# A change to a kernel

A Trainium2 kernel in Tile. Each change is traced through the code before it is run; then its result is given, and at the end why.

## The inputs

From the reference program:

~~~python
D_MODEL = 1024
BATCH = 1
SEQ = 1024
DEPTH = 1
DEC_BATCH = 8
DEC_SEQ = 1
PAST_LEN = 8192
PAGE_SIZE = 128
N_META = 16
D_MIX = D_MODEL
HG_WIDTH = D_MIX // 2
HG_HEAD_DIM = 128
HG_HEADS = HG_WIDTH // HG_HEAD_DIM
HG_CHUNK = 64
SSM_WIDTH = D_MIX - HG_WIDTH
SSM_HEAD_DIM = 64
SSM_HEADS = SSM_WIDTH // SSM_HEAD_DIM
SSM_GROUPS = 2
SSM_STATE = 128
SSM_CHUNK = 128
CONV_WIDTH = 4
CONV_DIM = SSM_WIDTH + 2 * SSM_GROUPS * SSM_STATE
D_FF = 2816
D_IN_PROJ = 4 * HG_WIDTH + SSM_WIDTH + CONV_DIM + SSM_HEADS
SPLITS = (HG_WIDTH, 2 * HG_WIDTH, 3 * HG_WIDTH, 4 * HG_WIDTH,
          4 * HG_WIDTH + SSM_WIDTH, 4 * HG_WIDTH + SSM_WIDTH + CONV_DIM)
EPS = 1e-6
kernel_name = 'hymba_hgrn2_mamba2_macaron_step'
_drawn_inputs = setup_inputs
def setup_inputs(seed: int = 0) -> dict:
    key = jax.random.key(seed)
    ks = jax.random.split(key, 32)
    f32 = jnp.float32
    def nrm(k, shape, scale):
        return scale * jax.random.normal(k, shape, f32)
    L = DEPTH
    dt0 = jnp.exp(jax.random.uniform(ks[20], (L, SSM_HEADS), f32, math.log(1e-3), math.log(1e-1)))
    return {
        'x_prompt': nrm(ks[0], (BATCH, SEQ, D_MODEL), 1.0),
        'x_sample': nrm(ks[1], (DEC_BATCH, DEC_SEQ, D_MODEL), 1.0),
        'state_hgrn': nrm(ks[2], (L, DEC_BATCH, HG_HEADS, HG_HEAD_DIM, HG_HEAD_DIM), 0.3),
        'state_ssm': nrm(ks[3], (L, DEC_BATCH, SSM_HEADS, SSM_HEAD_DIM, SSM_STATE), 0.1),
        'state_conv': nrm(ks[4], (L, DEC_BATCH, CONV_WIDTH - 1, CONV_DIM), 1.0),
        'meta_tokens': nrm(ks[5], (N_META, D_MODEL), 1.0),
        'lb_logits': nrm(ks[6], (L + 1, HG_WIDTH), 0.5),
        'norm_ffn1': 1.0 + nrm(ks[7], (L, D_MODEL), 0.02),
        'w_ffn1_gate': nrm(ks[8], (L, D_MODEL, D_FF), D_MODEL ** -0.5),
        'w_ffn1_up': nrm(ks[9], (L, D_MODEL, D_FF), D_MODEL ** -0.5),
        'w_ffn1_down': nrm(ks[10], (L, D_FF, D_MODEL), D_FF ** -0.5),
        'norm_mix': 1.0 + nrm(ks[11], (L, D_MODEL), 0.02),
        'w_in': nrm(ks[12], (L, D_MODEL, D_IN_PROJ), D_MODEL ** -0.5),
        'hg_norm': 1.0 + nrm(ks[13], (L, HG_WIDTH), 0.02),
        'conv_w': nrm(ks[14], (L, CONV_WIDTH, CONV_DIM), CONV_WIDTH ** -0.5),
        'conv_b': nrm(ks[15], (L, CONV_DIM), 0.01),
        'dt_bias': dt0 + jnp.log(-jnp.expm1(-dt0)),
        'a_log': jnp.log(jax.random.uniform(ks[21], (L, SSM_HEADS), f32, 1.0, 16.0)),
        'd_skip': 1.0 + nrm(ks[16], (L, SSM_HEADS), 0.1),
        'ssm_norm': 1.0 + nrm(ks[17], (L, SSM_WIDTH), 0.02),
        'w_out': nrm(ks[18], (L, D_MIX, D_MODEL), D_MIX ** -0.5),
        'norm_ffn2': 1.0 + nrm(ks[19], (L, D_MODEL), 0.02),
        'w_ffn2_gate': nrm(ks[22], (L, D_MODEL, D_FF), D_MODEL ** -0.5),
        'w_ffn2_up': nrm(ks[23], (L, D_MODEL, D_FF), D_MODEL ** -0.5),
        'w_ffn2_down': nrm(ks[24], (L, D_FF, D_MODEL), D_FF ** -0.5),
        'norm_final': 1.0 + nrm(ks[25], (D_MODEL,), 0.02),
    }
def setup_inputs(seed=0):
    import zlib
    import numpy as np
    out = dict(_drawn_inputs(seed))
    spreads = {}
    factors = {'norm_ffn1': 4.262,
     'hg_norm': 8.0,
     'conv_b': 4.043,
     'ssm_norm': 5.452,
     'norm_ffn2': 8.0,
     'norm_final': 2.804}
    for name, (base, spread) in spreads.items():
        noise = np.random.default_rng([zlib.crc32(name.encode()), seed]).standard_normal(out[name].shape)
        drawn = base * np.exp(spread * noise) if base else spread * noise
        out[name] = __import__('jax').numpy.asarray(drawn.astype(out[name].dtype))
    for name, factor in factors.items():
        out[name] = (out[name] * factor).astype(out[name].dtype)
    return out
~~~

## The kernel

This version passes the check below. Parts that the changes do not touch are left out, as marked.

~~~python
import math
from contextlib import ExitStack
import concourse.bass as bass
import concourse.tile as tile
from concourse import mybir
from concourse.masks import make_identity
from concourse._compat import with_exitstack
F32 = mybir.dt.float32
F32R = mybir.dt.float32r
U8 = mybir.dt.uint8
AF = mybir.ActivationFunctionType
ALU = mybir.AluOpType
# ... lines 13 to 15 left out
D = 1024
KT = D // P
NM = 16
SEQ = 1024
# ... lines 20 to 24 left out
Q = T // 4
# ... lines 26 to 37 left out
    def __init__(self, K, tag="s"):
        self.K = K
# ... lines 40 to 55 left out
class Core:
# ... lines 57 to 73 left out
        self.T, self.Q = n, n // 4
    def banks(self, n):
# ... lines 76 to 83 left out
        c, ps = self.junk
# ... lines 85 to 98 left out
    def psum2(self):
        assert self.pairs
        return self.acc.tile([P, 2, 512], F32, tag="acc", name=self.uid("acc"))
# ... lines 102 to 123 left out
    def split(self, src, hi, lo):
        self.nc.scalar.copy(hi, src)
        self.nc.vector.tensor_sub(lo, src, hi.bitcast(F32))
    def mm3(self, ps, whi, wlo, xhi, xlo, first, last, more=False):
        mm = self.nc.tensor.matmul
        mm(ps, whi, xhi, start=first, stop=False, skip_group_check=more)
        mm(ps, whi, xlo, start=False, stop=False, skip_group_check=more)
        mm(ps, wlo, xhi, start=False, stop=last, skip_group_check=more)
    def rstd(self, out, ps, w, after=None):
# ... lines 133 to 140 left out
        nc.scalar.activation(q, ps, AF.Ln, bias=self.eps)
# ... lines 142 to 147 left out
def rstd_wide(K, v, r, after, load=True):
# ... lines 149 to 152 left out
    with K.tc.issue_after(after.ins):
# ... lines 154 to 159 left out
        for vp, rp in parts:
            nc.vector.tensor_mul(vp, vp, rp)
            nc.vector.scalar_tensor_tensor(vp, vp, -1.0, rp, ALU.mult, ALU.mult)
            nc.vector.scalar_tensor_tensor(rp, vp, 3.0 * 2.0 ** (-2.0 / 3.0), rp, ALU.add, ALU.mult)
class Norm:
    def __init__(self, K, h, spread=None):
        self.K, self.h, self.spread = K, h, spread
# ... lines 167 to 173 left out
    def add(self, k, q):
        K = self.K
        hs = self.h[k][:, q * self.K.Q : q * self.K.Q + self.K.Q]
        if q not in self.sq:
            self.sq[q] = K.t(self.K.Q)
            self.an = K.nc.scalar.activation(self.sq[q], hs, AF.Square)
        else:
            t = K.t(self.K.Q)
            self.an = K.nc.scalar.activation(t, hs, AF.Square)
            K.nc.gpsimd.tensor_add(self.sq[q], self.sq[q], t)
    def begin(self, q, table=True):
        K = self.K
        if not self.spread and q // 2 not in self.rt:
            self.rt[q // 2] = K.t(2 * self.K.Q)
        ps = K.psm()
# ... lines 189 to 195 left out
    def begin_half(self, half):
        K = self.K
        nc = K.nc
        ps = [K.psm()[:, :self.K.Q] for i in range(2)]
# ... lines 200 to 204 left out
        def newton():
            nc.vector.scalar_tensor_tensor(l, r, -1.0, r, ALU.mult, ALU.mult)
            for i in range(2):
                li = l[:, i * self.K.Q : i * self.K.Q + self.K.Q]
                nc.vector.scalar_tensor_tensor(li, ps[i], EPS, li, ALU.add, ALU.mult)
            out = self.spread.tile()[:, half * 2 * self.K.Q : half * 2 * self.K.Q + 2 * self.K.Q]
            nc.vector.scalar_tensor_tensor(out, l, 3.0 * 2.0 ** (-2.0 / 3.0), r, ALU.add, ALU.mult)
# ... lines 212 to 214 left out
        self.K = K
# ... lines 216 to 224 left out
def new_x(K):
    K.xhi, K.xlo = ([K.slot("u", T, F32R) for k in range(KT)] for i in range(2))
def plain_x(K, norm, wcol, q):
    cs = slice(q * K.Q, q * K.Q + K.Q)
    xn = {}
    def job(k):
        if k < KT:
            xn[k] = K.t(K.Q)
            K.nc.vector.scalar_tensor_tensor(xn[k], norm.h[k][:, cs], wcol[:, k : k + 1], norm.r(q), ALU.mult, ALU.mult)
# ... lines 234 to 236 left out
    return [lambda k=k: job(k) for k in range(KT + 1)]
ORDER = (1, 6, 2, 5, 7, 3, 4)
class Blocks:
    def __init__(self, K, half):
        self.K, self.half = K, half
# ... lines 242 to 245 left out
    def scaled(self, h, wcol, ps, ks=range(4)):
# ... lines 247 to 252 left out
    def sum_(self, p):
        x, y = {5: (7, 1), 6: (3, 5), 7: (3, 7), 4: (2, 6)}[p]
        x, y = self.b[x], self.b[y]
        t = self.b[p] if p == 7 else self.new(p)
        self.K.nc.vector.tensor_sub(t, x, y)
# ... lines 258 to 266 left out
def proj(K, wh, wl, evac, chunks=CHUNKS):
    for c0, w in chunks:
        ps = K.psum()[:, :w]
        for k in range(KT):
            K.mm3(ps, wh[k], wl[k], K.xhi[k][:, c0 : c0 + w], K.xlo[k][:, c0 : c0 + w], k == 0, k == KT - 1)
# ... lines 272 to 276 left out
class Fill:
    def __init__(self, K, units):
        self.K = K
        self.units = units
        self.done = set()
        self.jobs, self.period, self.n = [], 1, 0
        self.steps = self.run()
    def run(self):
        K = self.K
# ... lines 286 to 288 left out
        for i, (name, _, begin, seq) in enumerate(self.units):
# ... lines 290 to 292 left out
            for u, (c0, w) in seq:
                wh, wl = weights[u]
                ps = K.psum()[:, :w]
                for k in range(KT):
                    K.mm3(ps, wh[k], wl[k], K.xhi[k][:, c0 : c0 + w], K.xlo[k][:, c0 : c0 + w], k == 0, k == KT - 1)
                    if k == KT - 1:
# ... lines 299 to 301 left out
    def __call__(self, n):
        for _ in range(n):
            next(self.steps, None)
            self.n += 1
            if self.jobs and self.n % self.period == 0:
                self.jobs.pop(0)()
# ... lines 308 to 310 left out
class Steps:
    def __init__(self):
        self.steps = []
        self.at = {}
    def before(self, i, fn):
        self.at.setdefault(max(i, 0), []).append(fn)
    def add(self, mm, post=None):
        self.steps.append((mm, post))
    def run(self):
        for i, (mm, post) in enumerate(self.steps):
            for fn in self.at.pop(i, ()):
                fn()
            mm()
            if post:
                post()
        for i in sorted(self.at):
            for fn in self.at[i]:
                fn()
class Left:
    def __init__(self, K, srcs, n):
        self.K, self.n = K, n
        self.srcs = dict(zip((1, 7, 4, 2), srcs))
# ... lines 333 to 336 left out
    def sum_(self, p, over=None):
        x, y, op = {5: (7, 4, ALU.add), 6: (5, 1, ALU.subtract), 7: (1, 7, ALU.subtract), 3: (2, 6, ALU.subtract)}[p]
        if over:
            self.raw[p] = self.raw[over]
        if p not in self.raw:
            self.raw[p] = self.K.raw(self.n * P)
        self.K.nc.vector.tensor_tensor(self.raw[p], self.raw[x], self.raw[y], op)
# ... lines 344 to 349 left out
    def split(self, p):
        self.hi(p)
        self.lo(p)
    def plan(self, S, s0, late, sums, order=ORDER, at=range(0, 14, 2), sat=None):
        his = [i - 4 + late for i in at]
        for ps, ds, fn in (
            ((1, 7, 4, 2), (-10, -10, -9, -9) if sums == 2 else (-11, -11, -10, -10), self.load),
            ((5, 6, 7, 3), sat or [d + sums for d in (-7, -7, -6, -4 if sums == 2 else -5)], self.sum_),
            (order, his, self.hi),
            (order, [d + 1 for d in his], self.lo),
        ):
            for p, d in zip(ps, ds):
                S.before(s0 + d, lambda p=p, fn=fn: fn(p))
def product(K, ps, w, op, n, first, last, more=False):
    for k in range(n):
        ks = slice(k * K.Q, k * K.Q + K.Q)
        wh, wl = (w[:, o + k * P : o + k * P + P] for o in (0, 512))
        K.mm3(ps, wh, wl, op[0][:, ks], op[1][:, ks], first and k == 0, last and k == n - 1, more)
class Unit:
    def __init__(self, K, w, ops, n, post):
        self.K, self.w, self.ops, self.n, self.post = K, w, ops, n, post
        self.ps = {}
    def bank(self, p, cs, mis):
        b = {2: 1, 3: 5, 4: 7}.get(p, p)
        if (b, cs) not in self.ps:
            K = self.K
            if len(cs) == 2:
                self.ps[b, cs] = K.psum2()[:, :, :self.K.Q]
# ... lines 378 to 380 left out
    def step(self, S, p, c, cs, mis=False):
        def mm():
            new = p in (1, 6, 5, 7)
            b = self.bank(p, cs, mis)
            product(self.K, b[:, cs.index(c)], self.w[p], self.ops[c][p], self.n, new, True, not new)
        S.add(mm, (lambda: self.post(p, slice(cs[0], cs[-1] + 1), self.bank(p, cs, mis))) if c == cs[-1] else None)
# ... lines 387 to 392 left out
class Inner:
    def __init__(self, K, ops, q):
        self.K, self.ops, self.q = K, ops, q
# ... lines 396 to 400 left out
        K, nc = self.K, self.K.nc
# ... lines 402 to 425 left out
        self.w, self.ps = {}, {}
# ... lines 427 to 430 left out
    def differences(self):
# ... lines 432 to 444 left out
    def product(self, p):
        K = self.K
        b = {6: 1, 7: 1, 4: 1, 3: 5}.get(p, p)
        new = b == p
        if new:
            self.ps[b] = K.psm()[:, : K.Q]
        i, o = {1: (0, 0), 2: (0, 256), 5: (1, 0), 6: (1, 256), 7: (2, 0), 3: (2, 256), 4: (3, 0)}[p]
        w, (hi, lo) = self.w[i], self.op[p]
        for k in range(2):
            wh, wl = (w[:, x + k * P : x + k * P + P] for x in (o, 512 + o))
            ks = slice(k * K.Q, k * K.Q + K.Q)
            K.mm3(self.ps[b], wh, wl, hi[:, ks], lo[:, ks], new and k == 0, k == 1, not new)
    def post(self, p):
        nc = self.K.nc
        z, v, x, y = self.z, self.v, self.out(0), self.out(1)
        ps = self.ps[{6: 1, 7: 1, 4: 1, 3: 5}.get(p, p)]
        def add(t, *terms):
            for u in terms:
                nc.vector.tensor_add(t, u, t)
        if p in (1, 7):
            nc.scalar.copy(z, ps)
        elif p == 6:
            nc.scalar.copy(v, ps)
        elif p == 5:
            add(y[:, 1], ps)
        elif p == 2:
            add(x[:, 0], ps, z)
        elif p == 3:
            add(x[:, 1], ps, v)
            add(y[:, 1], z)
        else:
            add(y[:, 0], ps)
def weight_tiles(K, wg, wu, f):
    fs = slice(f * P, f * P + P)
    return Left(K, [wg[:, 0:4, fs], wu[:, 0:4, fs], wu[:, 4:8, fs], wg[:, 4:8, fs]], 4)
def pair(K, S, wg, wu, f, ops, spread, hid, late_r, first=None):
    nc = K.nc
    s0 = len(S.steps)
    tm = {}
    left = weight_tiles(K, wg, wu, f)
    def temp(n, cs):
        n = {"g1": "x", "u0": "v"}.get(n, n) if f else n
        if n not in tm:
            tm[n] = halves(K.t(2 * K.Q))
        return tm[n][:, cs]
    def times_r(n, i, cs, src=None):
        t = temp(n, cs)
        nc.vector.tensor_mul(t, t if src is None else src, spread.lanes(i, cs))
        return t
    def post(p, cs, b):
        if p == 1:
            nc.scalar.copy(temp("z", cs), b)
        elif p == 6:
            nc.vector.tensor_add(temp("v", cs), b, temp("z", cs))
        elif p == 2 and f == 0:
            nc.scalar.copy(temp("g0", cs), b)
        elif p == 2:
            t = times_r("g0", 0, cs, b)
            nc.scalar.activation(t, t, AF.Silu)
        elif p == 5:
            nc.vector.tensor_add(temp("x", cs), b, temp("v", cs))
        elif p == 7:
            nc.vector.tensor_add(temp("u1", cs), b, temp("x", cs))
        elif p == 3:
            nc.vector.tensor_add(temp("g1", cs), b, temp("v", cs))
            if f == 0:
                return
            silu(1, cs)
            times_r("u1", 1, cs)
        else:
            nc.vector.tensor_add(temp("u0", cs), b, temp("v", cs))
            if f == 0:
                return
            times_r("u0", 0, cs)
            for n in range(2):
                product_(n, cs)
# ... lines 521 to 523 left out
    def product_(n, cs):
        if "h" not in tm:
            tm["h"] = True
            hid.append(K.slot("s", K.T))
        nc.vector.tensor_mul(halves(hid[0][:, n * 2 * K.Q : n * 2 * K.Q + 2 * K.Q])[:, cs], temp(f"g{n}", cs), temp(f"u{n}", cs))
    if not first:
        if f == 1:
            left.plan(S, s0, 1, 3, ORDER, (-1, 2, 2, 6, 8, 10, 12), (-2, -1, 1, 2))
        else:
            left.plan(S, s0, 0, 0)
        Unit(K, left.w, [o.op for o in ops], 4, post).both(S)
        return
    late = {}
    def post_first(p, cs, b):
        if p == 5:
            late[cs.start] = b
        else:
            post(p, cs, b)
            if p == 6:
                post(5, cs, late[cs.start])
    order = first(S, left)
    unit = Unit(K, left.w, [o.op for o in ops], 4, post_first)
    for b in order.split():
        c = "oe".index(b[0])
        unit.step(S, int(b[1]), c, (c,), True)
# ... lines 549 to 565 stand in the diff
    lefts = [weight_tiles(K, wg, wu, 2 * i + x) for x in range(2)]
    tm, hid, banks = [{}, {}], [[], []], {}
    def temp(x, n):
        n = {"g0": "z", "g1": "x", "u0": "v", "u1": "w"}.get(n, n)
        if n not in tm[x]:
            tm[x][n] = halves(K.t(2 * K.Q))
        return tm[x][n]
    def times_r(x, n, src=None):
        t = temp(x, n)
        nc.vector.tensor_mul(t, t if src is None else src, spread.lanes(int(n[1]), slice(0, 2)))
        return t
    def step(x, p, c):
        b = 5 if p == 5 else 1
        if (x, b) not in banks:
# ... lines 580 to 597 stand in the diff
        if c in "NM":
            inner = inners[c]
            if n == "+":
                if "tmp" not in inners:
                    inners["tmp"] = K.slot("u", K.T)
                p, t = {"N": (2, "z"), "M": (3, "x")}[c]
                inner.begin(lefts[0].raw[p], lefts[1].raw[p], inners["tmp"], lambda x: temp(x, t))
                inner.sums()
            elif n == "-":
                inner.differences()
            else:
                {"h": inner.hi, "l": inner.lo}[n[0]](int(n[1]))
            return
        if c == "S":
# ... lines 612 to 618 stand in the diff
            t = times_r(x, f"g{p}")
            nc.scalar.activation(t, t, AF.Silu)
        elif c == "p":
            if not hid[x]:
                hid[x].append(K.slot("s", K.T))
            nc.vector.tensor_mul(halves(hid[x][0][:, p * 2 * K.Q : p * 2 * K.Q + 2 * K.Q]), temp(x, f"g{p}"), temp(x, f"u{p}"))
        elif c == "s":
# ... lines 626 to 645 stand in the diff
    " P00 s00 r00 k4 P10 s10 r10 P20 s20 r20",
    1: "P01 s01 P11 s11 P21 s21 r01 r11 r21",
    2: "P30 s30 P4 s40 s41 P31 s31 wh01 wl01 oC7 wh07 oL7 wl07",
    3: "r30 r40 r41 r31 oc3 ol3",
    4: "wh02 wl02 wh04 wl04 oc1 ol1",
    5: "T0 sT0 vT0 dt0 T1 wh11 wl11 sT1 vT1",
    6: "T2 oc2 ol2 sT2 vT2 wh17 wl17",
    7: "q0 T3 sT3 vT3 oS5",
    8: "q1 T4 sT4 vT4 wh12 wl12 wh14 wl14",
# ... lines 655 to 670 left out
    30: "a2", 31: "a4", 32: "a0 a1", 33: "a3 a5 ec7", 34: "el7", 35: "b0", 36: "b1", 37: "b2", 41: "b4", 42: "b3 ec4", 43: "el4", 44: "b5",
}
def plain_tiles(K, S, wg, wu, x, ops, spread, columns1, columns, hid):
    nc = K.nc
    lefts = []
    for f in range(2):
        lefts.append(weight_tiles(K, wg, wu, f))
    tm = {}
    banks = {}
    def temp(f, n):
        if (f, n) not in tm:
            tm[f, n] = halves(K.t(2 * K.Q))
        return tm[f, n]
    def times_r(f, n):
        t = temp(f, n)
        nc.vector.tensor_mul(t, t, spread.lanes(int(n[1]), slice(0, 2)))
# ... lines 687 to 690 left out
    def product_(f, n):
        if not hid[f]:
            hid[f].append(K.slot("s", K.T))
        nc.vector.tensor_mul(halves(hid[f][0][:, n * 2 * K.Q : n * 2 * K.Q + 2 * K.Q]), temp(f, f"g{n}"), temp(f, f"u{n}"))
    LATE = (silu, 0), (silu, 1), (times_r, "u0"), (product_, 0), (times_r, "u1"), (product_, 1)
    turned = {}
    def do(name):
        c, n = name[0], name[1:]
        if c in "oe":
            b, p = ops["oe".index(c)], int(n[-1])
            if n[0] == "S":
                b.sum_(p)
            else:
                {"c": b.cast, "l": b.low}[n[0].lower()](p, -p if n[0] in "CL" else None)
        elif c == "w":
# ... lines 706 to 710 left out
        elif c == "x":
            i = int(n[0])
            x.load((i, slice(int(n[1]) * 512, int(n[1]) * 512 + 512) if len(n) > 1 else slice(0, D)))
        elif c == "P":
            turned[n] = x.place(int(n[0]), int(n[1:] or 0))
        elif c == "T":
            turned["T" + n] = x.turn(int(n))
        elif c in "srv":
# ... lines 719 to 722 left out
            elif n[0] == "T":
# ... lines 724 to 726 left out
        elif c == "q":
            x.square(int(n))
        elif c == "k":
            K.keep_clock(int(n))
        elif c in "ab":
            fn, *args = LATE[int(n)]
            fn("ab".index(c), *args)
        else:
            {"tbl": lambda: nc.scalar.preload_act_table_set("sqrt_and_others"), "col1": columns1, "col": columns, "dt0": lambda: x.store(0), "dt1": lambda: x.store(1), "norm": x.rms, "diag": x.diagonal, "tsilu": lambda: nc.scalar.preload_act_table_set("silu_and_others")}.get(name, lambda: x.spread_r(int(n)))()
    s0 = len(S.steps)
    for i, names in PLAN1.items():
        for name in names.split():
            if i < 0:
                do(name)
            else:
                S.before(s0 + i, lambda name=name: do(name))
    for f, q, m, b in STEPS1:
        p = {("g", 0): 1, ("u", 0): 7, ("u", 1): 4, ("g", 1): 2}[m, b]
        key = {(0, 0): 1, (0, 1): 2, (1, 0): -7, (1, 1): 3}[q % 2, b]
        def mm(f=f, q=q, m=m, b=b, p=p, key=key):
            if b == 0:
                banks[f, q, m] = K.psum()[:, : K.Q]
            if (f, q) == (0, 0):
                for k in range(4):
                    nc.tensor.matmul(banks[f, q, m], lefts[f].raw[p][:, k * P : k * P + P], ops[0].b[key][:, k * K.Q : k * K.Q + K.Q], start=b == 0 and k == 0, stop=b == 1 and k == 3)
                return
            product(K, banks[f, q, m], lefts[f].w[p], ops[q // 2].op[key], 4, b == 0, b == 1)
        def post(f=f, q=q, m=m):
            nc.scalar.copy(temp(f, f"{m}{q % 2}")[:, q // 2], banks[f, q, m])
        S.add(mm, post if b else None)
FP = DFF // P // 2
DORDER = (1, 5, 6, 7, 3, 4, 2)
GROUPS = [(0, 4), (4, 4), (8, 3)]
class Hidden:
    def __init__(self, K):
# ... lines 762 to 780 stand in the diff
        def load(g, c):
            i, n = GROUPS[g]
            op[c][g] = K.slot("u", n * self.K.Q, F32R), K.slot("u", n * self.K.Q, F32R)
            K.nc.sync.dma_start(op[c][g][1].bitcast(F32), self.d[p][:, c, i : i + n].rearrange("p n t -> p (n t)"))
        def hi(g, c):
            hi, lo = op[c][g]
            K.nc.scalar.copy(hi, lo.bitcast(F32))
        def lo(g, c):
            hi, lo = op[c][g]
            K.nc.vector.tensor_sub(lo, lo.bitcast(F32), hi.bitcast(F32))
        for (g, c), l, s in zip([(g, c) for g in range(3) for c in range(2)], *at):
# ... lines 792 to 795 left out
def down(K, S, wdv, hidden, src, h, after):
    nc = K.nc
    s0 = len(S.steps)
    hs = []
    sums, w = {}, {}
    def tiles(j):
        for _ in range(2):
            h.append(K.slot("s", K.T))
            hs.append(h[-1].rearrange("p (c n t) -> p c n t", c=2, n=2))
    def residual(o, at):
        box = []
        def load():
            box.append(K.slot("u", K.T))
            nc.sync.dma_start(box[0], src(o))
        S.before(at - 8, load)
        S.before(at, lambda: nc.vector.tensor_add(h[o], h[o], box[0]))
    for o in range(KT):
        residual(o, s0 + 74 + 5 * o)
    def pieces(p, j, g, b, tag, late=0):
        i0, n = GROUPS[g]
        raw = {}
        def load(a):
            i, o = {11: (0, 0), 12: (1, 0), 21: (0, 1), 22: (1, 1)}[a]
            raw[a] = K.raw(n * P)
            nc.sync.dma_start(raw[a].rearrange("p (k c) -> p k c", k=n), wdv[:, 2 * i0 + i : 2 * (i0 + n) : 2, (2 * j + o) * P : (2 * j + o) * P + P])
        def val(x):
            return raw[x] if x in raw else sums[j, g]
        def sum_(x, y, op):
            if p == 5:
                if (j % 2, g) == (0, 0):
                    sums["slots"] = [K.slot("u", 1024) for _ in range(3)]
                sums[j, g] = sums["slots"][g][:, j % 2 * 512 : j % 2 * 512 + n * P]
            nc.vector.tensor_tensor(raw[22] if p == 7 else sums[j, g], val(x), val(y), op)
        def hi():
            src = val({1: 11, 7: 22, 4: 22, 2: 12}.get(p, 0))
            w[p, j, g] = K.ws() if tag is None else K.slot(tag, 1024, F32R)
            nc.scalar.copy(w[p, j, g][:, : n * P], src)
            box.append(src)
        def lo():
            t = w[p, j, g]
            nc.vector.tensor_sub(t[:, 512 : 512 + n * P], box[0], t[:, : n * P].bitcast(F32))
        box = []
# ... lines 838 to 845 stand in the diff
        product(K, ps, w[p, j, g], op[c][g], GROUPS[g][1], g == 0, g == 2)
    def post(p, j, cs, b):
        if p == 1:
# ... lines 849 to 859 stand in the diff
                    then(2 * j + i, 2 * c + n)
    for a, p in enumerate(DORDER):
        b = s0 + 24 * a
        if a == 0:
# ... lines 864 to 869 stand in the diff
                box = []
                for g in range(3):
                    pieces(p, j, g, b + 6 * j + 2 * g, None, (4, 3, 2, 1)[3 * j + g] if a == 0 and 3 * j + g < 4 else 0)
                    for c in range(2):
                        def mm(p=p, j=j, g=g, c=c, op=op, box=box):
                            if not box:
                                box.append(K.psum2()[:, :, :K.Q])
                            matmuls(p, j, g, c, op, box[0][:, c])
                        S.add(mm, (lambda p=p, j=j, box=box: post(p, j, slice(0, 2), box[0])) if (g, c) == (2, 1) else None)
        else:
            S.before(b, lambda: K.banks(1))
            then = after(S, h, b - 48 + 24, b + 12, b + 24)
            for j in range(KT // 2):
                for g in range(3):
                    pieces(p, j, g, b + 3 * j + g, None if j < 2 else "u", (0, 0, 1, 2, 3, 4)[3 * j + g] if j < 2 else 0)
            for c in range(2):
                for j in range(KT // 2):
                    box = []
                    for g in range(3):
                        def mm(p=p, j=j, g=g, c=c, op=op, box=box):
                            if not box:
                                box.append((K.psum() if c or j else K.psm())[:, :K.Q])
                            matmuls(p, j, g, c, op, box[0])
                        S.add(mm, (lambda p=p, j=j, c=c, box=box: post(p, j, slice(c, c + 1), box[0][:, None])) if g == 2 else None)
def ffn(K, wg, wu, wd, ops, spread, src, first, after, late_r=14, plain=None):
# ... lines 895 to 899 left out
    with K.tc.manual_schedule(engines={E.PE, E.DVE, E.Activation, E.SP}):
        S = Steps()
        S.before(len(STEPS1) if plain else 14, lambda: K.banks(2))
        hidden = Hidden(K)
        inners = {"N": Inner(K, ops, 2), "M": Inner(K, ops, 3)}
        def operands(name, at, step, late):
            def make():
                tiles = [K.t(2 * K.Q) for n in range(3)] if name == "N" else wide()
                made, last = inners[name].operands(tiles)
                for n, fn in enumerate(made):
                    S.before(at + step * n // 2, fn)
                for n, fn in enumerate(last):
                    S.before(late + n, fn)
            S.before(at - 1, make)
# ... lines 914 to 916 left out
        for i in range(NF // 2):
            s0 = len(S.steps)
            if i >= 3:
                nested_pair(K, S, wgv, wuv, i, ops, spread, inners, hidden, i == NF // 2 - 1)
                continue
            if i == 1:
                operands("M", s0 + 18, 5, s0 + 54)
                operands("N", s0 + 40, 4, s0 + 70)
            hid = [[], []]
# ... lines 926 to 932 stand in the diff
                pair(K, S, wgv, wuv, f, ops, spread, hid[f % 2], late_r, first if f == 0 else None)
# ... lines 934 to 940 stand in the diff
    return h
def constants(K, a):
    nc = K.nc
    cst = K.const
    K.ident = cst.tile([P, P], F32, name="ident")
    make_identity(nc, K.ident)
    K.ones = {}
    for n in (1, D):
        K.ones[n] = cst.tile([P, P], F32, name=f"ones{n}")
        nc.vector.memset(K.ones[n], 1.0 / n)
    K.eps = cst.tile([P, 1], F32, name="eps")
    nc.vector.memset(K.eps, EPS)
    K.lna = cst.tile([P, 1], F32, name="lna")
# ... lines 954 to 966 left out
    K.col = K.const.tile([P, n - 8], F32, name="col")
    K.pc = {name: K.col[:, o - 8 : o - 8 + r] for name, (o, r) in off.items()}
# ... lines 969 to 971 left out
        ps = K.psm()
# ... lines 973 to 975 left out
def constants_mix(K, a):
    nc = K.nc
    cst = K.const
    K.st, K.st0 = K.pack(), K.pack("u")
    K.tri = cst.tile([P, P], F32, name="tri")
    nc.gpsimd.affine_select(K.tri, K.ones[1], pattern=[[1, P]], compare_op=ALU.is_ge, fill=0.0, base=0, channel_multiplier=-1)
    K.mid = cst.tile([P, 32], U8, name="mid")
    for r in range(0, P, 32):
        nc.gpsimd.tensor_copy(K.mid[r : r + 32], K.ident[r : r + 32, r : r + 32])
    K.mask = {}
# ... lines 986 to 995 left out
        K.mask[m] = u
    K.four = cst.tile([P, 32], F32, name="four")
# ... lines 998 to 1007 left out
    K.lb = cst.tile([P, 4], F32, name="lb")
    K.oml = cst.tile([P, 4], F32, name="oml")
    nc.vector.tensor_mul(K.lb, e[:, 0:4], e[:, 8:12])
    nc.vector.tensor_scalar(K.oml, K.lb, -1.0, 1.0, ALU.mult, ALU.add)
    K.dtb = K.st.tile([P, 8])
    nc.sync.dma_start(K.dtb, a["dt_bias"].to_broadcast([P, 8]))
    K.an = K.st.tile([P, 8])
# ... lines 1015 to 1017 left out
    K.dcol = K.st.tile([P, 4])
    for hf in range(2):
        nc.sync.dma_start(K.dcol[64 * hf : 64 * hf + 64, :], a["d_skip"].rearrange("l (j f) -> f l j", f=2)[hf].to_broadcast([64, 4]))
    K.sel16 = cst.tile([16, 8], F32, name="sel16")
# ... lines 1022 to 1029 left out
class Input:
    def __init__(self, K, a, wcol, ops, spread):
        self.K, self.wcol, self.ops, self.spread = K, wcol, ops, spread
# ... lines 1033 to 1042 left out
        for i, cs in tiles:
# ... lines 1044 to 1050 left out
    def place(self, i, b0=0):
        K = self.K
        t0, n = self.tiles[i]
        m = 4 if n == P else 8
        ps = K.psm()
        for k in range(m):
            K.nc.tensor.transpose(ps[:, k * n : k * n + n], self.x[i][:, (4 * b0 + k) * P : (4 * b0 + k + 1) * P], K.ident[:n, :n])
        def parts(b):
            src = ps.rearrange("p (k t) -> p k t", t=n) if n == P else ps[:, : KT * n].rearrange("p (k t) -> p k t", t=n)[:, 4 * b : 4 * b + 4]
            for q in range(4):
                c0, c1 = max(t0, q * Q), min(t0 + n, q * Q + Q)
                if c0 < c1:
                    yield q, slice(c0 - q * Q, c1 - q * Q), src[:, :, c0 - t0 : c1 - t0]
        def scaled(b):
            for q, cs, src in parts(b):
                w = self.wcol[:, 4 * b : 4 * b + 4, None].broadcast_to([P, 4, cs.stop - cs.start])
                K.nc.vector.tensor_tensor(self.block(b, q)[:, :, cs], src, w, ALU.mult)
# ... lines 1068 to 1071 left out
    def turn(self, k):
        K = self.K
        ps = K.psm()
# ... lines 1075 to 1077 left out
        def scaled():
            for q, c0, c1 in qs:
                K.nc.scalar.activation(self.block(k // 4, q)[:, k % 4, : c1 - c0], ps[:, c0:c1], AF.Identity, scale=self.wcol[:, k : k + 1])
        def raw(copy=K.nc.scalar.copy):
# ... lines 1082 to 1084 left out
    def block(self, b, q):
        o = self.ops[q // 2]
        p = {(0, 0): 1, (0, 1): 7, (1, 0): 2, (1, 1): 3}[b, q % 2]
        if p not in o.b:
            o.new(p)
        return o.b[p].rearrange("p (k t) -> p k t", k=4)
# ... lines 1091 to 1096 left out
        self.K.nc.scalar.activation(self.x[i], self.x[i], AF.Square, accum_out=self.st[:n, 0, i : i + 1])
    def store(self, half, bs=(0, 1)):
        dv = self.d.rearrange("(b k p) t -> b p k t", p=P, b=2)
        for q in (2 * half, 2 * half + 1):
            for b in bs:
                self.K.nc.sync.dma_start(dv[b][:, :, q * Q : q * Q + Q], self.raw[b, q])
    def rms(self):
        K = self.K
        token_rstd(K, *(self.st[:, j] for j in range(3)))
    def diagonal(self):
        K = self.K
        self.diag = K.slot("u", T)
        for i, (t0, n) in enumerate(self.tiles):
            K.nc.scalar.activation(self.diag[:, t0 : t0 + n], K.ident[:, :n], AF.Identity, scale=self.st[:, 1, i : i + 1])
    def spread_r(self, q):
        K = self.K
        ps = K.psm()[:, :Q]
# ... lines 1114 to 1118 left out
def token_sqrt(K, v, r):
    K.nc.vector.tensor_scalar(v, v, 1.0 / D, EPS, ALU.mult, ALU.add)
    K.nc.scalar.activation(r, v, AF.Sqrt)
def token_newton(K, v, r, q):
    nc = K.nc
    nc.vector.reciprocal(r, r)
    nc.vector.scalar_tensor_tensor(q, r, -0.5, r, ALU.mult, ALU.mult)
    nc.vector.tensor_mul(q, q, v)
    nc.vector.scalar_tensor_tensor(r, q, 1.5, r, ALU.add, ALU.mult)
def ssm_project(K, a, o):
# ... lines 1129 to 1131 left out
    rw = K.st0.tile([P, KT, 8])
    nc.sync.dma_start(rw, wv[:, :, C_DT : C_DT + 8])
    wd = K.sml.tile([P, KT, 16], F32R, tag="wdt", name="wdt", bufs=1)
# ... lines 1135 to 1137 left out
    def proj_dt(c):
        c0, w = CHUNKS[c]
        ps = K.psum()
        for k in range(KT):
            nc.tensor.matmul(ps[:16, :w], wd[:, k], K.xhi[k][:, c0 : c0 + w], start=k == 0, stop=False)
            nc.tensor.matmul(ps[:16, :w], wd[:, k], K.xlo[k][:, c0 : c0 + w], start=False, stop=k == KT - 1)
# ... lines 1144 to 1146 left out
    ps = K.psm()
# ... lines 1148 to 1151 left out
    K.xs = []
# ... lines 1153 to 1163 left out
    def conv(k, rt):
# ... lines 1165 to 1167 left out
        nc.vector.tensor_scalar(act[:, :TP], rt[:, 0:TP], cw[0], cb, ALU.mult, ALU.add)
        nc.vector.tensor_scalar(act[:, TP:T], sb[:, k, :, 0], cw[0], cb, ALU.mult, ALU.add)
        for j in range(1, 4):
            nc.vector.scalar_tensor_tensor(act[:, :TP], rt[:, j : j + TP], cw[j], act[:, :TP], ALU.mult, ALU.add)
            sj = sb[:, k, :, j] if j < 3 else rt[:, 3 + TP : 3 + T]
            nc.vector.scalar_tensor_tensor(act[:, TP:T], sj, cw[j], act[:, TP:T], ALU.mult, ALU.add)
        nc.scalar.copy(tails[:, k::8], rt[:, TP : TP + 11])
        nc.scalar.activation(act, act, AF.Silu)
        K.xs.append(act)
# ... lines 1177 to 1184 left out
    proj_first(K, [unit(k) for k in range(3)])
# ... lines 1186 to 1191 left out
def ssm_decay(K, dtT):
    nc = K.nc
    ps = K.psm()
    for c, (t0, n) in enumerate(CT):
# ... lines 1196 to 1198 left out
        return (K.st if name in ("dt", "dta", "cum", "wdec", "ecl") else K.st0).tile([P, 80])
    K.dt = small("dt")
# ... lines 1201 to 1207 left out
    nc.vector.tensor_scalar(u, x, -1.0, None, ALU.mult)
# ... lines 1209 to 1214 left out
    nc.vector.tensor_scalar(q, z2, 2.0 / 17, 2.0 / 15, ALU.mult, ALU.add)
# ... lines 1216 to 1223 left out
    K.da = da
# ... lines 1225 to 1229 left out
    K.cum = small("cum")
# ... lines 1231 to 1235 left out
    K.wdec = small("wdec")
# ... lines 1237 to 1240 left out
    K.ecl = small("ecl")
# ... lines 1242 to 1246 left out
    K.cumd = K.dram.tile([72, P], F32, name="cumd")
    nc.sync.dma_start(K.cumd, ct)
def ssm_scan(K, a, o, fill, conv_rows):
# ... lines 1250 to 1254 left out
    def front(c):
        t0, n = CT[c]
        r8 = slice(8 * c, 8 * c + 8)
# ... lines 1258 to 1261 left out
        cs = slice(t0, t0 + n)
# ... lines 1263 to 1289 left out
    def back(c, hT):
        t0, n = CT[c]
        r8 = slice(8 * c, 8 * c + 8)
        cs = slice(t0, t0 + n)
        mt, ec, bt, xdt, xw = state.pop(c)
        ps = K.psm()
# ... lines 1296 to 1302 left out
        py = K.psm()
# ... lines 1304 to 1314 left out
        for j in range(4):
            yj = ec[:, j, :n] if c > 0 else pyv[:, j, :n]
            nc.vector.scalar_tensor_tensor(xs[j][:, cs], xs[j][:, cs], K.dcol[:, j : j + 1], yj, ALU.mult, ALU.add)
# ... lines 1318 to 1334 left out
    K.y = xs
# ... lines 1336 to 1423 left out
    ps = K.psm()
# ... lines 1425 to 1448 left out
        nc.tensor.matmul(ps, K.ones[1], sq, start=True, stop=True)
        return nc.scalar.activation(sq, ps, AF.Identity, scale=1.0 / n, bias=K.eps)
# ... lines 1451 to 1453 left out
    for ps, c0, w in pieces:
        nc.scalar.activation(vh[:, c0 : c0 + w], ps[:, :w], AF.Square)
    fill(6)
    for ps, c0, w in pieces:
# ... lines 1458 to 1463 left out
        for ps, c0, w in [pieces[k] for k in ks]:
# ... lines 1465 to 1484 left out
def hgrn_unit(K, a, hd, x, u, later=None):
# ... lines 1486 to 1491 left out
        K.last_act = nc.scalar.activation(u[x][:, cs], src, AF.Silu)
# ... lines 1493 to 1496 left out
        K.last_act = nc.scalar.activation(f, src, AF.Sigmoid)
# ... lines 1498 to 1500 left out
        K.last_act = nc.scalar.copy(u[x][:, cs], src)
# ... lines 1502 to 1515 left out
def hgrn_scan(K, a, o, hd, u, fill):
# ... lines 1517 to 1521 left out
        return K.sml.tile([r, w], F32, tag=tag, name=K.uid(tag), bufs=1)
# ... lines 1523 to 1526 left out
        ps = K.psm()
# ... lines 1528 to 1531 left out
    ps = K.psm()
# ... lines 1533 to 1565 left out
    ps = K.psm()
# ... lines 1567 to 1570 left out
    def diagonal(ps=ps):
# ... lines 1572 to 1578 left out
        ps = K.psm()[:, :P]
# ... lines 1580 to 1583 left out
        ps = K.psm()
# ... lines 1585 to 1594 left out
        ps = K.psm()
# ... lines 1596 to 1612 left out
            def copy(m=m, nb=nb, ps=ps):
                pvm = pd.rearrange("p c (b s i) -> p c b s i", s=2, i=m)[:, :, :, 1]
                nc.vector.copy_predicated(pvm, K.mask[m].rearrange("p (b i) -> p b i", i=m)[:, None].broadcast_to([P, 8, nb, m]), ps[:, :P].rearrange("p (c b i) -> p c b i", c=8, i=m))
                if m == 16:
                    for r in range(0, P, 32):
                        nc.scalar.copy(pv[r : r + 32, :, r : r + 32], pd[r : r + 32])
# ... lines 1619 to 1645 left out
        for copy in copies:
# ... lines 1647 to 1659 left out
        ps = K.psm()
# ... lines 1661 to 1664 left out
    ps = K.psm()
# ... lines 1666 to 1688 left out
    pieces = []
# ... lines 1690 to 1709 left out
    for ps, c0, w in pieces:
# ... lines 1711 to 1713 left out
    for ps, c0, w in pieces:
        cs = slice(c0, c0 + w)
# ... lines 1716 to 1719 left out
        cs = slice(c0, c0 + TO // 4)
        nc.vector.tensor_mul(g[:, cs], g[:, cs], r[:, cs])
def out_proj(K, a, h, part, ops, half, after=None):
# ... lines 1723 to 1736 left out
def store_tokens(K, o, t0, n, yt):
# ... lines 1738 to 1740 left out
    if np_ < n:
        s0 = t0 + np_ - SEQ
# ... lines 1743 to 1745 left out
        self.K, self.o, self.h, self.nf = K, o, h, nf
        self.t0, self.n = q * K.Q + P * i, P
    def begin(self):
        K, n = self.K, self.n
        self.st = K.sml.tile([P, 4], F32, tag="ssq", name=K.uid("ssq"))
        self.yt = K.slot("u", D)
        self.ps = []
# ... lines 1753 to 1771 left out
        self.K, self.o, self.h, self.nf = K, o, h, nf
    def begin(self):
        h, Q = self.h, self.K.Q
# ... lines 1775 to 1788 left out
        K = self.K
# ... lines 1790 to 1801 left out
        K, st = self.K, self.st
        self.ps = [K.psum(), K.psum(), K.psm()]
# ... lines 1804 to 1812 left out
        K, st = self.K, self.st
# ... lines 1814 to 1838 left out
def body(ctx, tc, a, o):
    nc = tc.nc
    K = Core(ctx, tc)
# ... lines 1842 to 1848 left out
    def before(S, i, *fns):
        for fn in fns:
            S.before(i, (lambda fn=fn: fn[0](*fn[1:])))
# ... lines 1852 to 1855 left out
    def after1(S, h, e3, e0, e1):
# ... lines 1857 to 1859 left out
        jobs = []
# ... lines 1861 to 1903 left out
    order = "q0 f0 v0 g0 q1 f1 v1 g1 q2 f2 v2 g2 z0 q3 f3 v3 z1 g3".split()
    raw = ("q0", "f0", "g0", "q1", "g3")
    K.y = K.xs[0:4]
    jobs = []
    fill = Fill(K, [ssm_gate(K, a, int(n[1]), jobs) if n[0] == "z" else hgrn_unit(K, a, int(n[1]), n[0], us[int(n[1])], later if n in raw else None) for n in order])
    kept, opa = [], {}
    with K.tc.manual_schedule(engines={mybir.EngineType.PE}):
# ... lines 1911 to 1918 left out
        for hd in range(NH):
# ... lines 1920 to 1925 left out
            pieces = hgrn_scan(K, a, o, hd, us[hd], fill)
# ... lines 1927 to 2039 left out
        for q, i, at, end in ((1, 0, e3 + 6, 3), (1, 1, e0 - 8, 3), (3, 0, e0 - 5, 3), (3, 1, e0 - 2, 3), (0, 0, e0 + 1, 3), (0, 1, e0 + 3, 2)):
# ... lines 2041 to 2082 left out
~~~

## The check

Each version is built for the chip and then run in the instruction-level simulator with its race detector on. The run must end, and the outputs must be finite and agree with the reference within bounds. A version can fail by a data race, a semaphore race, a deadlock, NaN or inf, wrong values, a read of memory that it has not written, or a refusal by the build. The simulator fills memory that was never written with NaN and refuses most reads of bytes that still belong to an earlier tile. Tile gives a tile its slot at its first write; tiles of one tag take their slots in the order in which the code first writes them, while other ready work may be reordered; a deadlock over slots is found when the kernel is built.

## Change 1, to the kernel above

~~~diff
--- before.py
+++ after.py
@@ -549,17 +549,17 @@
     cs = slice(0, 2)
     for i, (fn, *args) in enumerate(((silu, 0, cs), (silu, 1, cs), (times_r, "u0", 0, cs), (product_, 0, cs), (times_r, "u1", 1, cs), (product_, 1, cs))):
         S.before(s0 + late_r + i + 2, lambda fn=fn, args=args: fn(*args))
-STEPS2 = "a1 M15 a5 M62 a6 M73 a7 M4 a4 b1 N15 b5 N62 b6 N73 b7 N4 b4"
-STEPS3 = "a1 M15 a5 M62 a6 M73 a7 M4 a4 b1 N15 b5 N62 b6 N73 L15 b7 N4 L62 b4 L73 L4"
+STEPS2 = "a1 M15 a6 M62 a7 M73 a5 M4 a4 b1 N15 b6 N62 b7 N73 b5 N4 b4"
 PLAN2 = {
-    -8: "da1 da7 da4", -5: "ha1", -4: "la1 sa5", -3: "da2", -2: "ha5", -1: "la5 sa7 sa6", 1: "ha6", 2: "la6 sa3", 4: "ha7", 5: "la7 db1 db7 db4",
-    7: "ha4", 8: "la4 db2", 9: "hb1", 10: "lb1 sb5", 11: "N+ Nh0", 12: "hb5 Nl0 Nh1", 13: "lb5 Nl1 sb7 sb6", 14: "N-", 15: "hb6", 16: "lb6 sb3 Nh2",
-    17: "Nl2", 18: "hb7", 19: "lb7", 20: "Nh3", 21: "Nl3 hb4", 22: "lb4", 24: "ga0", 26: "pa0", 27: "gb0", 28: "S1", 30: "pb0", 32: "S2",
+    -8: "da1 da7 da4", -5: "ha1", -4: "la1 sa5", -3: "da2 sa7 sa6", -2: "ha6", -1: "la6", 1: "ha7", 2: "la7 sa3", 4: "ha5", 5: "la5", 6: "db1 db7 db4",
+    7: "ha4", 8: "la4 db2", 9: "hb1", 10: "lb1 sb5", 11: "sb7 sb6 N+ Nh0", 12: "hb6 Nl0 Nh1", 13: "lb6 Nl1", 14: "N-", 15: "hb7", 16: "lb7 sb3 Nh2",
+    17: "Nl2", 18: "hb5", 19: "lb5", 20: "Nh3", 21: "Nl3 hb4", 22: "lb4", 24: "ga0", 25: "M+ Mh0", 26: "pa0 Ml0 Mh1", 27: "gb0 Ml1", 28: "M-", 29: "S1",
+    30: "pb0 Mh2", 31: "Ml2", 32: "S2", 34: "Mh3", 35: "Ml3",
 }
-PLAN_M = {25: "M+ Mh0", 26: "Ml0 Mh1", 27: "Ml1", 28: "M-", 30: "Mh2", 31: "Ml2", 34: "Mh3", 35: "Ml3",
-    38: "ga1", 40: "pa1", 41: "gb1", 42: "D5", 43: "pb1", 44: "S5", 45: "S3 D7", 47: "S7", 48: "D6", 50: "S6 D4", 52: "S4"}
-PLAN_L = {18: "M+ Mh0", 19: "Ml0 Mh1", 20: "Ml1", 21: "M-", 24: "Mh2", 25: "Ml2", 26: "Mh3", 27: "Ml3",
-    31: "ga1", 32: "gb1", 33: "pa1", 34: "pb1", 35: "D5", 36: "S3 D7", 37: "S5", 38: "S7", 39: "D6", 41: "S6 D4", 43: "S4"}
+FILL = (("M15", 30), ("M62", 33), ("M73", 36), ("M4", 39)), (("M15", 29), ("M62", 31), ("M73", 33), ("M4", 35))
+TAIL = {
+    38: "ga1", 40: "pa1", 41: "gb1", 43: "pb1", 45: "S3 D7", 46: "D5", 48: "S7", 49: "S5", 50: "D6", 52: "S6 D4", 54: "S4",
+}, {34: "ga1", 36: "pa1 gb1", 38: "pb1", 39: "S3", 40: "D7", 41: "D5", 42: "S7", 43: "S5", 44: "D6", 46: "S6 D4", 48: "S4"}
 def nested_pair(K, S, wg, wu, i, ops, spread, inners, hidden, ends):
     nc = K.nc
     s0 = len(S.steps)
@@ -580,18 +580,15 @@
             banks[x, b] = K.psum2()[:, :, : K.Q]
         ps = banks[x, b]
         product(K, ps[:, c], lefts[x].w[p], ops[c].op[p], 4, p in (1, 5), True, p not in (1, 5))
-        if p in (6, 7):
-            nc.scalar.copy(temp(x, "v" if p == 6 else "w")[:, c], ps[:, c])
         if not c:
             return
-        if p == 1:
-            nc.scalar.copy(temp(x, "z"), ps)
-        elif p == 6:
-            nc.vector.tensor_add(temp(x, "x"), banks[x, 5], temp(x, "v"))
-        elif p == 7:
-            nc.vector.tensor_add(temp(x, "w"), banks[x, 5], temp(x, "w"))
+        if p in (1, 6, 7):
+            nc.scalar.copy(temp(x, {1: "z", 6: "v", 7: "w"}[p]), ps)
+        elif p == 5:
+            nc.vector.tensor_add(temp(x, "x"), ps, temp(x, "v"))
+            nc.vector.tensor_add(temp(x, "w"), ps, temp(x, "w"))
             times_r(x, "u1")
-        elif p == 4:
+        else:
             times_r(x, "u0", ps)
     def do(name):
         c, n = name[0], name[1:]
@@ -612,7 +609,7 @@
             hidden.store(i, hid, int(n))
             return
         if c == "D":
-            hidden.difference(hid, int(n))
+            hidden.sum_(hid, int(n))
             return
         x, p = "ab".index(n[0]), int(n[1])
         if c == "g":
@@ -626,20 +623,25 @@
             lefts[x].sum_(p, {6: 1}.get(p))
         else:
             {"d": lefts[x].load, "h": lefts[x].hi, "l": lefts[x].lo}[c](p)
-    for plan in (PLAN2, PLAN_L if ends else PLAN_M):
+    for plan in (PLAN2, TAIL[ends]):
         for at, names in plan.items():
             for name in names.split():
                 S.before(s0 + at, lambda name=name: do(name))
-    for name in (STEPS3 if ends else STEPS2).split():
+    def inner_step(name):
+        inner = inners[name[0]]
+        for p in name[1:]:
+            inner.product(int(p))
+            inner.post(int(p))
+    for name in STEPS2.split():
         if name[0] in "ab":
             for c in range(2):
                 S.add(lambda x="ab".index(name[0]), p=int(name[1]), c=c: step(x, p, c))
+        elif name[0] == "N":
+            S.add(lambda name=name: inner_step(name))
         else:
-            def mm(inner=inners["M" if name[0] == "L" else name[0]], ps=name[1:]):
-                for p in ps:
-                    inner.product(int(p))
-                    inner.post(int(p))
-            S.add(mm if name[0] != "M" or i > 3 else lambda: None)
+            S.add(lambda: None)
+    for name, at in FILL[ends]:
+        S.before(s0 + at, lambda name=name: inner_step(name))
 STEPS1 = [(f, q, m, b) for f, qs in ((0, (0, 1)), (1, (0, 1)), (0, (3, 2)), (1, (3, 2))) for q in qs for b in range(2) for m in "gu"]
 PLAN1 = {
     -1: "x00 x10 x20 k14 wd01 x01 x11 x21 wd07 wd02 x30 x4 x31 wd04 x5 x6 x7 x8 x9 wd11 wd17 wd12 wd14 tbl col1"
@@ -762,19 +764,18 @@
         self.K = K
         self.d = {p: K.dram.tile([P, 2, FP, self.K.Q], F32, name=K.uid("hd")) for p in ORDER}
     def block(self, hid, p):
-        n = {1: 0, 5: 0, 12: 1, 7: 1, 2: 2, 4: 2, 3: 3, 6: 3}[p]
+        n = {1: 0, 12: 1, 5: 1, 2: 2, 4: 2, 3: 3, 7: 3, 6: 3}[p]
         return hid[n // 2][0][:, n % 2 * 2 * self.K.Q : n % 2 * 2 * self.K.Q + 2 * self.K.Q]
-    def difference(self, hid, p):
-        x, y = {5: (12, 1), 7: (3, 12), 6: (3, 5), 4: (2, 6)}[p]
-        self.K.nc.vector.tensor_sub(self.block(hid, p), self.block(hid, x), self.block(hid, y))
+    def sum_(self, hid, p):
+        t, x = (self.block(hid, n) for n in {7: (3, 12), 5: (12, 1), 6: (7, 1), 4: (2, 6)}[p])
+        self.K.nc.gpsimd.dma_start(t, x, accum_op=ALU.add)
     def store(self, i, hid, p):
         self.K.nc.sync.dma_start(self.d[p][:, :, i, :], halves(self.block(hid, p)))
-    def jobs(self, S, i, hid, stores, differences):
-        for p, at in zip((1, 3, 2), stores):
+    def jobs(self, S, i, hid, e0, e1):
+        for p, at in ((1, e0 + 2), (3, e1 + 1), (2, e1 + 2), (7, e1 + 5), (5, e1 + 6), (6, e1 + 9), (4, e1 + 11)):
+            if p > 3:
+                S.before(at - (2 if p == 4 or p == 6 else 3), lambda p=p: self.sum_(hid, p))
             S.before(at, lambda p=p: self.store(i, hid, p))
-        for p, (at, then) in zip((5, 7, 6, 4), differences):
-            S.before(at, lambda p=p: self.difference(hid, p))
-            S.before(then, lambda p=p: self.store(i, hid, p))
     def load(self, S, p, at):
         K = self.K
         op = [{}, {}]
@@ -838,8 +839,8 @@
         for a in {1: (11,), 5: (21, 22), 6: (11,), 7: (22,), 3: (12,), 4: (22,), 2: (12,)}[p]:
             S.before(b - 13, lambda a=a: load(a))
         if p in (5, 6, 7, 3):
-            x, y = {5: (21, 22), 6: (0, 11), 7: (22, 0), 3: (12, 0)}[p]
-            S.before(b - 9, lambda: sum_(x, y, ALU.add if p == 5 else ALU.subtract))
+            x, y = {5: (22, 21), 6: (0, 11), 7: (0, 22), 3: (12, 0)}[p]
+            S.before(b - 9, lambda: sum_(x, y, ALU.add if p == 6 else ALU.subtract))
         S.before(b - 8 + late, hi)
         S.before(b - 7 + late, lo)
     def matmuls(p, j, g, c, op, ps):
@@ -849,11 +850,11 @@
             tiles(j)
             for i in range(2):
                 for n in range(2):
-                    nc.scalar.mul(hs[2 * j + i][:, cs, n], b, 0.5)
+                    nc.scalar.mul(hs[2 * j + i][:, cs, n], b, -0.5 if n else 0.5)
             return
         for i, n in {5: ((0, 1), (1, 1)), 6: ((0, 1), (1, 0), (1, 1)), 7: ((1, 0), (1, 1)), 3: ((0, 1),), 4: ((1, 0),), 2: ((0, 0),)}[p]:
             t = hs[2 * j + i][:, cs, n]
-            nc.vector.scalar_tensor_tensor(t, b, 0.5, t, ALU.mult, ALU.add)
+            nc.vector.scalar_tensor_tensor(t, b, -0.5 if (p in (6, 3, 4)) != (n == 1) else 0.5, t, ALU.mult, ALU.add)
         for i, n in {3: ((0, 1), (1, 1)), 4: ((1, 0),), 2: ((0, 0),)}.get(p, ()):
             if then:
                 for c in range(cs.start, cs.stop):
@@ -864,6 +865,8 @@
             at = [b + k for k in (-14, -11, -11, -9, -2, -2)], [b + k for k in (-8, -7, -6, -5, 1, 2)]
         else:
             at = [b - 22 + 3 * m for m in range(6)], [b - 16 + 3 * m for m in range(6)]
+            if a == 1:
+                at[0][4:], at[1][4:] = (b - 5, b - 5), (b - 2, b - 1)
         op = hidden.load(S, p, at)
         if a < 6:
             for j in range(KT // 2):
@@ -926,7 +929,7 @@
             if plain and i == 0:
                 plain(S, wgv, wuv, hid)
                 e = len(S.steps) + 20
-                hidden.jobs(S, i, hid, (e, e + 1, e + 2), ((e + 2, e + 5), (e + 3, e + 6), (e + 4, e + 8), (e + 6, e + 10)))
+                hidden.jobs(S, i, hid, e - 2, e)
                 continue
             e = []
             for f in (2 * i, 2 * i + 1):
@@ -934,7 +937,7 @@
                 e.append(len(S.steps))
             if i == 0:
                 e = late_r + 6, max(late_r + 7, e[1])
-            hidden.jobs(S, i, hid, (e[0] + 2, e[1] + 1, e[1] + 2), ((e[0] + 4, e[0] + 8), (e[1] + 2, e[1] + 5), (e[1] + 4, e[1] + 8), (e[1] + 6, e[1] + 10)))
+            hidden.jobs(S, i, hid, *e)
         h = []
         down(K, S, wdv, hidden, src, h, after)
         S.run()
~~~

### Trace

1. The diff, hunk by hunk:
   - `STEPS2`/`PLAN2`/`FILL`/`TAIL`: product order becomes 1,6,7,5,4. The inner product M moves to timed calls, and the D and S jobs are re-timed.
   - `step`: copies of product 6 and 7 sums now take both lanes of `banks[x, 1]`. Bank 5 is added after them, into temps x and w.
   - `do` "D": calls `hidden.sum_` in place of `difference`.
   - Step construction: M becomes `S.before` calls at `FILL[ends]`, and empty steps stand in their old places.
   - `Hidden`: blocks 5 and 7 move, and the vector subtractions become accumulating GpSimd DMAs. `jobs` gets new times.
   - `pieces`: the weight sums for 5, 6 and 7 change sign or operand order.
   - `post` in `down`: signs on the 0.5 factor now depend on p and n.
   - `down` load times: g=2 loads of p=5 move to b-5.
   - `ffn`: two new calls of `jobs`.

2. Does the new product order keep the values in `step`? For p=1, `product` starts bank 1, and after c=1 it is copied to z. Product 6 accumulates on bank 1 and is copied to v. Product 7 accumulates on bank 1 and is copied to w. Product 5 starts bank 5, then `x = ps + v` and `w = ps + w`. Previously x was bank5 plus the sum through 6, and w was bank5 plus the sum through 7. These are the same sums. Product 4 still accumulates on bank 1, after w was copied, and multiplies into u0. The temps are written before they are read.

3. Can M run before its operands? `STEPS2` now holds 10 a-steps, 10 b-steps, 4 M and 4 N, so 28 steps. `M15` at s0+30 is step 2 of the next pair, its former place after `a1`. `M-` is at 28, `Mh2`/`Ml2` at 30/31, `Mh3`/`Ml3` at 34/35, and `M4` at 39. In the last pair `M4` is at 35, the same index as `Ml3`. The plans are registered before `FILL`, so `Ml3` is issued first. The next pair's `M+` is at 53 on the same scale, after 39. The order holds.

4. Do the block overwrites in `Hidden` lose data? The map is 1→0; 12 and 5→1; 2 and 4→2; 3, 7 and 6→3. In `TAIL[False]`, S3 precedes D7 at 45, D7 adds 12 into block 3, and D5 at 46 then adds 1 into block 1. S7 is at 48, S5 at 49, D6 at 50 (block 3 += block 0), S6 then D4 at 52 (block 2 += block 3), S4 at 54. S2 at 32 is long before D4. In `jobs`, stores 3, 2, 7, 5, 6, 4 are at e1+1, 2, 5, 6, 9, 11, and sums 7, 5, 6, 4 at e1+2, 3, 7, 9. Store 6 and sum 4 share index e1+9, but both only read block 3. Every store precedes its overwrite in code order.

5. Is the accumulating DMA legal? `K.nc.gpsimd.dma_start(t, x, accum_op=ALU.add)` is issued on SWDGE, both ends in SBUF, both F32. The Trainium skill's DMA page allows accumulate during DMA only from GpSimd, and warns that nothing holds the destination bytes between its read and its write, so earlier accesses need a semaphore. Both ends are tile views, so Tile's tracking supplies those waits. Source and destination are different blocks.

6. Do late loads read d before it is stored? For p=5, b = s0+24 and the g=2 loads are now at b-5, so index 19. The last pair's S5 at 43 is index 43-28 = 15 of `down`. S6 is 18 there, and its g=2 loads start at 48-22+12 = 38. The stores come first.

7. Now the signs. Write X1, X12, X2, X3 for the four hidden blocks and S = X3+X12+X1. The new operands are 7 = X3+X12, 5 = X12+X1, 6 = S, and 4 = X2+S. The operands used in products 1, 3 and 2 are unchanged. The gate and up products that fill the blocks have no sign change in the printed lines.

8. The new weights, W11, W12, W21, W22 by the code `a`:
   - p=5: `(22, 21)` with subtract gives W22-W21.
   - p=6: sums + 11 gives W22-W21+W11.
   - p=7: `(0, 22)`, sums minus 22, gives W11-W21.
   - p=3: 12 minus sums gives W12-W22+W21-W11.
   - p=1, 4, 2 use W11, W22, W12 plain. p=7 overwrites only its own `raw[22]`, since p=4 loads its own in its own `raw`.

9. Output (0,0): p=1 at +0.5 and p=2 at +0.5 give W11 X1 + W12 X2, as wanted.
   Output (0,1), n=1: p=1 is -, p=5 is -, p=6 is + (`True != True` is false), p=3 is +. The sum is -W11X1 -(W22-W21)(X12+X1) +(W22-W21+W11)S +(W12-W22+W21-W11)X3 = W11X12 + W12X3. Right.
   Output (1,1): signs -, -, +, - for 1, 5, 6, 7 give W21X12 + W22X3. Right.

10. Output (1,0), n=0: p=1 is +, p=6 is - , p=7 is +. The sum so far is W11X1 -(W22-W21+W11)S +(W11-W21)(X3+X12) = W21X1 - W22S. Product 4 is W22(X2+S), which must be added to leave W21X1 + W22X2. But the code reads `-0.5 if (p in (6, 3, 4)) != (n == 1) else 0.5`. For p=4, n=0 this is `True != False`, so the factor is -0.5. The result is W21X1 - W22X2 - 2W22S.

11. Could another line flip p=4? The removed form used `2 - 6` with weight W22 and factor +0.5, and the old identity also closes: p1+p6+p7 gave W21X1 + W22·(6), plus W22(X2-6). The new operand is `t += x` with t = block 2 and x = block 6, so it has a plus sign. `hi` for p=4 copies `val(22)` with `nc.scalar.copy`, and `lo` subtracts from the same source; neither negates. `load` and `matmuls` are unchanged in their printed lines. No flip exists, so the sign is wrong.

12. Size: half of the output rows (o=1) in the first token half of each pair get a wrong FFN term, by -W22X2 - W22S at factor 1, comparable to the FFN output itself. It is finite.

13. Weighing: the M timing, block overwrites, accumulate DMAs and load order close in code order. Step 10's fault holds on every schedule. The forecast is finite but wrong outputs, from the sign of product 4 in `post`.

Verdict before the run: it gives wrong values (chance of passing: 4 in 100).

### Result

The version produced NaN or inf.

~~~text
NonfiniteError: hd_2_108 has 33536 nan elements, 33.33333333333333%
~~~

## Trying a fix

The message reports a read of hidden storage, hd_2_108, with 33536 NaN elements, one third: a [P, 3 * Q] load of group (8, 3) in which one block, pair 10, is unwritten (128 * 262, Q likely 262). `STEPS3` had 32 steps, so S1 at 28 preceded the product 1 loads at b-2 = 30. The change ends the last pair after 28 steps and puts S1 at 29, while those loads fall at 26: they read before the store exists. The other stores precede their loads. S1 has to be issued at 26, after `pa0`, which writes its block; the pair registers its jobs before `down`. Moving the load instead would shift slot order. Step 10's sign of product 4 is a second fault, hidden by this one, and is mended too.

~~~diff
--- before.py
+++ after.py
@@ -554,5 +554,5 @@
     -8: "da1 da7 da4", -5: "ha1", -4: "la1 sa5", -3: "da2 sa7 sa6", -2: "ha6", -1: "la6", 1: "ha7", 2: "la7 sa3", 4: "ha5", 5: "la5", 6: "db1 db7 db4",
     7: "ha4", 8: "la4 db2", 9: "hb1", 10: "lb1 sb5", 11: "sb7 sb6 N+ Nh0", 12: "hb6 Nl0 Nh1", 13: "lb6 Nl1", 14: "N-", 15: "hb7", 16: "lb7 sb3 Nh2",
-    17: "Nl2", 18: "hb5", 19: "lb5", 20: "Nh3", 21: "Nl3 hb4", 22: "lb4", 24: "ga0", 25: "M+ Mh0", 26: "pa0 Ml0 Mh1", 27: "gb0 Ml1", 28: "M-", 29: "S1",
+    17: "Nl2", 18: "hb5", 19: "lb5", 20: "Nh3", 21: "Nl3 hb4", 22: "lb4", 24: "ga0", 25: "M+ Mh0", 26: "pa0 S1 Ml0 Mh1", 27: "gb0 Ml1", 28: "M-",
     30: "pb0 Mh2", 31: "Ml2", 32: "S2", 34: "Mh3", 35: "Ml3",
 }
@@ -855,5 +855,5 @@
         for i, n in {5: ((0, 1), (1, 1)), 6: ((0, 1), (1, 0), (1, 1)), 7: ((1, 0), (1, 1)), 3: ((0, 1),), 4: ((1, 0),), 2: ((0, 0),)}[p]:
             t = hs[2 * j + i][:, cs, n]
-            nc.vector.scalar_tensor_tensor(t, b, -0.5 if (p in (6, 3, 4)) != (n == 1) else 0.5, t, ALU.mult, ALU.add)
+            nc.vector.scalar_tensor_tensor(t, b, -0.5 if (p in (6, 3)) != (n == 1) else 0.5, t, ALU.mult, ALU.add)
         for i, n in {3: ((0, 1), (1, 1)), 4: ((1, 0),), 2: ((0, 0),)}.get(p, ()):
             if then:
~~~

At index 26 the order becomes `pa0`, S1, then the product 1 loads of `down`, so Tile sees the store before the read and makes the load wait. No tile or slot order changes. With product 4 at +0.5 the output (1,0) closes to W21X1 + W22X2, and the other three outputs already close. The remaining risks are a slot deadlock, a left-out line of the operand loads, or a fault in the new accumulating DMAs that the NaN hid. Chance of passing: 82 in 100.

The patched version passed the check.

The run confirms the pair of edits, not each alone; the sign line rests on the algebra, and nothing ran on a chip. The patch cures the early read and keeps the change. In the last pair the store of block 1 and its load now share index 26, with the store issued first. The lines that place the loads at the offsets of `down` (792 to 795) are left out; the third of NaN in a group of three blocks and the pass after the patch fit this reading. Moving the g=2 loads behind `S1` would also put the store first. "Moving the load instead would shift slot order" was a guess about slots, not shown by any run.

## Why change 1 failed

The rule is in the code: a load of `self.d[p]` must be issued after every store into the blocks it reads, because a wait on an earlier writer cannot cover a write that is issued later. What protected these lines before was the longer last pair: `S1` then came two indices ahead of the g=2 loads of product 1.

A chip would be harmed: the load fetches whatever the DRAM held, which need not be NaN.

The second fault has its own rule: each product's sign in `post` must fit its operand's sign. Once operand 4 became X2+S, product 4 had to be added at n=0.

The trace in hindsight. Step 6 went wrong. It says "The stores come first" after comparing only p=5 (store at 15, load at 19) and p=6 (18 against 38). p=1 was never compared, although step 3 counted 28 steps and the diff printed both `S1` at 29 and the load offsets `(-14, -11, -11, -9, -2, -2)`. Step 4 traced stores only against overwrites, not against loads.

Step 13's "load order close in code order" is therefore false, and its forecast of finite outputs fell with it.

Steps 7 to 11 hold: product 4 needs a plus sign at n=0, and the patched version has it. That second fault would give finite wrong values. No run showed it, because the NaN came first.

To carry over. When a change shortens a step list that later stages index from, or moves a store or a load, recompute each store's index against every load of the same DRAM tile, for every p and above all the earliest-loaded one.
